# A change to a kernel

A Trainium2 kernel in Tile. Each change is traced through the code before it is run; then its result is given, and at the end why.

## The inputs

From the reference program:

~~~python
D_MODEL = 1024
BATCH = 1
SEQ = 512
DEPTH = 2
N_HEADS = 16
HEAD_DIM = D_MODEL // N_HEADS
D_FF = -(-8 * D_MODEL // (3 * 256)) * 256
N_A_LAYERS = DEPTH // 2
N_B_LAYERS = DEPTH - N_A_LAYERS
BLOCK = 128
ROPE_THETA = 10000.0
NORM_EPS = 1e-6
DILATED_BRANCHES = ((128, 1), (512, 4), (2048, 16))
N_A_LAYERS_2 = DEPTH // 2
N_B_LAYERS_2 = DEPTH - N_A_LAYERS_2
HG_HEADS = 8
HG_DIM = D_MODEL // HG_HEADS
HG_CHUNK = 32
SW_Q_HEADS = 16
SW_KV_HEADS = 4
SW_HEAD_DIM = D_MODEL // SW_Q_HEADS
SW_GROUP = SW_Q_HEADS // SW_KV_HEADS
SW_WINDOW = 128
REL_BUCKETS = 32
REL_MAX_DIST = 128
FFN_DIM = 2816
CONV_WIDTH = 3
ALPHA = (2.0 * DEPTH) ** 0.25
BETA = (8.0 * DEPTH) ** -0.25
LN_EPS = 1e-5
RMS_EPS = 1e-6
_drawn_inputs = setup_inputs
def setup_inputs(seed=0):
    out = dict(first_inputs(seed))
    for name, value in second_inputs(seed + 1).items():
        if name != "x":
            out[name + "_2"] = value
    return out
def setup_inputs(seed=0):
    import zlib
    import numpy as np
    out = dict(_drawn_inputs(seed))
    spreads = {}
    factors = {'norm_mix': 3.402,
     'norm_kv': 8.0,
     'norm_ffn': 3.038,
     'norm_final': 2.821,
     'hgrn_lb_logits_2': 4.947,
     'hgrn_gnorm_w_2': 29.438,
     'swa_sinks_2': 31.274,
     'rel_bias_2': 4.545,
     'ffn_conv_b_2': 8.0}
    for name, (base, spread) in spreads.items():
        noise = np.random.default_rng([zlib.crc32(name.encode()), seed]).standard_normal(out[name].shape)
        drawn = base * np.exp(spread * noise) if base else spread * noise
        out[name] = __import__('jax').numpy.asarray(drawn.astype(out[name].dtype))
    for name, factor in factors.items():
        out[name] = (out[name] * factor).astype(out[name].dtype)
    return out
~~~

## The kernel

This version passes the check below. Parts that the changes do not touch are left out, as marked.

~~~python
import math
import numpy as np
import concourse.bass as bass
from concourse import mybir
F32 = mybir.dt.float32
F32R = mybir.dt.float32r
I32 = mybir.dt.int32
U8 = mybir.dt.uint8
AF = mybir.ActivationFunctionType
ALU = mybir.AluOpType
PSUM = bass.MemoryType.PSUM
P = 128
# ... lines 13 to 23 left out
def plan():
    out = []
    def cols(w, m, ks=range(KT), gain=None):
        out.append((w, [(k, m) for k in ks], gain))
    def rows(w, c, gain=None):
        for k0 in (0, 4):
            out.append((w, [(k, cc) for k in range(k0, k0 + 4) for cc in (c, c + 1)], gain))
    def late_out(w):
        for m in range(8):
            cols(w, m, range(LATE))
        for m0 in range(0, 8, LATE_M):
            out.append((w, [(k, m) for m in range(m0, m0 + LATE_M) for k in range(LATE, KT)], None))
    def gated(wa, ca, wb, cb, wd):
        for f0, nf in CHUNKS:
            for f in range(f0, f0 + nf):
                cols(wa, ca + f)
                cols(wb, cb + f)
# ... lines 41 to 50 left out
    for s in range(4):
        for c in (0, 1):
            cols("kv", 2 * s + c, gain="norm_kv")
        for c in (0, 1):
            cols("q_b", 2 * s + c, gain="norm_mix1")
        rows("kv", 8 + 2 * s, gain="norm_kv")
# ... lines 57 to 89 left out
CONSTS = (("ident", 128), ("ntri", 128), ("causal", 128), ("cos", 512), ("sin", 512), ("lncount", 512),
          ("lvl", 7 * 64), ("hot", 384))
# ... lines 92 to 97 left out
def _shape_constants():
# ... lines 99 to 125 left out
    hot = np.zeros((33, 384))
    hot[np.where(ok, bucket, 0), np.arange(384)] = ok
    hot[32] = np.where(ok, 0.0, NEG)
    put("hot", hot)
    return c
def _lay_out(x, norm_mix, w_qkv_a, w_o_a, norm_kv, w_kv, w_q_b, w_o_b, norm_ffn, w_gate, w_up, w_down,
# ... lines 132 to 142 left out
    blocks = plan()
    w = np.zeros((len(blocks), P, 1024), np.float32)
    for i, (name, tiles, _) in enumerate(blocks):
        m = mats[name]
        for t, (k, c) in enumerate(tiles):
# ... lines 148 to 162 left out
    return {
        "xT": np.ascontiguousarray(x[0].T.reshape(KT, P, S).transpose(1, 0, 2)),
        "w": w, "vecs": v, "consts": _shape_constants(),
        "rel": np.ascontiguousarray(rel_bias_2), "sinks": np.ascontiguousarray(swa_sinks_2),
# ... lines 167 to 169 left out
        self.items, self.i = items, -1
    def next(self):
        self.i += 1
        return self.items[self.i % len(self.items)]
# ... lines 174 to 179 stand in the diff
        o, w = VOFF[name]
        return self.vecs[:, o:o + w] if j is None else self.vecs[:, o + j:o + j + 1]
    def load_const(self, tile, name, n=P):
        o, w = COFF[name]
        self.nc.gpsimd.dma_start(out=tile, in_=self.A["consts"][0:n, o:o + w])
    def w_dma(self, i):
        if i >= len(self.blocks):
            return
        nc, (name, tiles, gain) = self.nc, self.blocks[i]
        n = len(tiles) * P
        st = self.ring.tile([P, 1024], F32, name="wst", bufs=2)
        nc.sync.dma_start(out=st[:, 0:n], in_=self.A["w"][i, :, 0:n])
        if gain:
            k0 = tiles[0][0]
            nk = len(set(k for k, _ in tiles))
            g = self.vec(gain)[:, k0:k0 + nk]
            v = st[:, 0:n].rearrange("p (k c) -> p k c", k=nk)
            nc.gpsimd.tensor_tensor(out=v, in0=v, in1=g.unsqueeze(2).to_broadcast([P, nk, n // nk]), op=ALU.mult)
        self.staged[i] = st
    def w_split(self, i):
        if i >= len(self.blocks):
            return
        nc = self.nc
        n = len(self.blocks[i][1]) * P
        st = self.staged.pop(i)
        hi = self.ring.tile([P, 1024], F32R, name="whi", bufs=3)
        lo = self.ring.tile([P, 1024], F32R, name="wlo", bufs=3)
        nc.scalar.activation(out=hi[:, 0:n], in_=st[:, 0:n], func=AF.Copy)
# ... lines 208 to 213 stand in the diff
                self.n_dma += 1
            self.w_split(self.n_split)
            self.n_split += 1
# ... lines 217 to 223 stand in the diff
        self.w_ahead(i + ahead)
        return self.split.pop(i)
    def mm3(self, out, lh, ll, rh, rl, start):
        self.mm(out, lh, rh, start)
        self.mm(out, lh, rl, False)
        self.mm(out, ll, rh, False)
    def cols(self, name, ks, rhs, bank, evac, first=True):
        hi, lo = self.w_next(name)
        for t, k in enumerate(ks):
            c = slice(t * P, (t + 1) * P)
            self.mm3(bank, hi[:, c], lo[:, c], rhs[0][:, k, :], rhs[1][:, k, :], t == 0)
            if t % 4 == 3 and t + 1 < len(ks):
                yield
# ... lines 237 to 255 stand in the diff
            out = bank[:, 256 * (i % 2):256 * (i % 2) + 256]
            ts = slice(i * P, (i + 1) * P)
            for k in range(KT):
                hi, lo = wb[k // 4]
                c = slice((k % 4) * 256, (k % 4 + 1) * 256)
                xh, xl = lhs[0][:, k, ts], lhs[1][:, k, ts]
                self.mm(out, xh, hi[:, c], k == 0 and i % 2 == 0)
                self.mm(out, xl, hi[:, c], False)
                self.mm(out, xh, lo[:, c], False)
# ... lines 265 to 271 left out
    def late_b(self, name, rhs, banks, evac):
        nk = KT - LATE
        for m0 in range(0, 8, LATE_M):
            hi, lo = self.w_next(name)
            for j in range(LATE_M):
                bank = banks.next()
                for kk in range(nk):
                    t = nk * j + kk
                    c = slice(t * P, (t + 1) * P)
                    self.mm3(bank, hi[:, c], lo[:, c], rhs[0][:, LATE + kk, :], rhs[1][:, LATE + kk, :], kk == 0)
                evac(m0 + j, bank)
            yield
    def weave(self, lin, n_lin, side, n_side):
        done = 0
        for j in range(n_lin):
            next(lin, None)
            while done < n_side * (j + 1) // n_lin:
                next(side, None)
                done += 1
        run(lin)
# ... lines 292 to 304 stand in the diff
            nc.scalar.activation(out=self.acc, in_=src, func=AF.Square)
# ... lines 306 to 312 stand in the diff
    def rsqrt(self, y, v, t):
        ve = self.nc.vector
        ve.tensor_scalar(out=y.bitcast(I32), in0=v.bitcast(I32), scalar1=-0.5, scalar2=1597463007.0,
                         op0=ALU.mult, op1=ALU.add)
        for _ in range(3):
            ve.tensor_tensor(out=t, in0=y, in1=y, op=ALU.mult)
            ve.scalar_tensor_tensor(out=t, in0=t, scalar=-0.5, in1=v, op0=ALU.mult, op1=ALU.mult)
            ve.scalar_tensor_tensor(out=y, in0=t, scalar=1.5, in1=y, op0=ALU.add, op1=ALU.mult)
    def rms_stats(self):
        nc, bk, sm = self.nc, self.bank[7], self.small
        for i in range(4):
            self.mm(bk[:, 2 * i:2 * i + 2], self.acc[:, i * P:(i + 1) * P], self.ones[:, 0:2], i == 0)
        nc.vector.tensor_scalar(out=sm[:, 0:4], in0=bk[:, 0:8:2], scalar1=1.0 / 1024, scalar2=1e-6,
                                op0=ALU.mult, op1=ALU.add)
# ... lines 327 to 330 left out
    def rms_bcast(self):
        bk = self.bank[7]
        for i in range(4):
            self.mm(bk[:, i * P:(i + 1) * P], self.ones, self.dg[:, i, :], i == 0)
        self.nc.scalar.activation(out=self.r_bc, in_=bk, func=AF.Copy)
    def ln_part(self, m, bank, first):
        nc, x = self.nc, self.x[:, m, :]
        (self.add_alpha if first else self.add_res)(m, bank)
        if m == 0:
            self.mm(self.bank[7], self.mean_w, x, True)
        nc.vector.tensor_tensor(out=x, in0=x, in1=self.bank[7], op=ALU.subtract)
        if m == 0:
            nc.gpsimd.tensor_copy(out=self.acc1, in_=x)
        else:
            nc.gpsimd.tensor_tensor(out=self.acc1, in0=self.acc1, in1=x, op=ALU.add)
# ... lines 346 to 351 stand in the diff
            self.mm(bk[:, 4 * i + 2:4 * i + 4], self.acc[:, ts], self.ones[:, 0:2], False)
        nc.vector.tensor_scalar(out=sm, in0=bk[:, 0:16:2], scalar1=1.0 / 1024, scalar2=None, op0=ALU.mult)
        mu, ms, t, r = sm[:, 0:8:2], sm[:, 1:8:2], self.small2[:, 0:4], self.r_tok
        nc.vector.tensor_tensor(out=t, in0=mu, in1=mu, op=ALU.mult)
        nc.vector.scalar_tensor_tensor(out=ms, in0=ms, scalar=1e-5, in1=t, op0=ALU.add, op1=ALU.subtract)
        self.rsqrt(r, ms, t)
        nc.vector.tensor_tensor(out=mu, in0=mu, in1=r, op=ALU.mult)
        for i in range(4):
# ... lines 360 to 367 stand in the diff
        for i in range(4):
            self.mm(b2[:, i * P:(i + 1) * P], self.ones, self.dg2[:, i, :], i == 0)
        nc.scalar.activation(out=self.r_bc, in_=b2, func=AF.Copy)
        ts = {}
        def scale(m):
            t = ts[m] = self.tmp.tile([P, S], F32, name="sq", bufs=3)
            nc.vector.tensor_tensor(out=t, in0=self.x[:, m, :], in1=bk, op=ALU.mult)
            nc.gpsimd.tensor_tensor(out=t, in0=t, in1=self.r_bc, op=ALU.subtract)
        def affine(m):
            t = ts.pop(m)
            nc.scalar.activation(out=self.x[:, m, :], in_=t, func=AF.Identity, scale=self.vec(g, m), bias=self.vec(b, m))
            if split:
                nc.scalar.activation(out=self.xn[0][:, m, :], in_=t, func=AF.Identity, scale=self.vec(g, m),
                                     bias=self.vec(b, m))
                nc.vector.tensor_tensor(out=self.xn[1][:, m, :], in0=self.x[:, m, :],
                                        in1=self.xn[0][:, m, :].bitcast(F32), op=ALU.subtract)
            else:
                nc.sync.dma_start(out=self.out[:, m, :], in_=self.x[:, m, :])
        for m in range(KT + 2):
            if m < KT:
                scale(m)
            if m >= 2:
# ... lines 390 to 403 stand in the diff
        self.ident = f.tile([P, P], F32, name="ident")
        self.x = f.tile([P, KT, S], F32, name="x")
# ... lines 406 to 413 stand in the diff
        self.load_const(self.ident, "ident")
        self.ones = f.tile([P, P], F32, name="ones")
        nc.vector.memset(self.ones, 1.0)
        self.mean_w = f.tile([P, P], F32, name="mean_w")
# ... lines 418 to 420 left out
        self.acc = f.tile([P, S], F32, name="acc")
# ... lines 422 to 426 left out
    def setup2(self):
        nc, f = self.nc, self.fix
        self.lb = f.tile([P, 16], F32, name="lb")
        t = f.tile([P, 32], F32, name="lbt")
        l0, l1 = self.vec("lb0"), self.vec("lb1")
        nc.vector.tensor_tensor(out=t[:, 0:8], in0=l0, in1=l1, op=ALU.max)
        nc.vector.tensor_tensor(out=t[:, 8:16], in0=l0, in1=t[:, 0:8], op=ALU.subtract)
        nc.vector.tensor_tensor(out=t[:, 16:24], in0=l1, in1=t[:, 0:8], op=ALU.subtract)
        nc.scalar.activation(out=t[:, 8:24], in_=t[:, 8:24], func=AF.Exp)
        nc.vector.tensor_tensor(out=t[:, 24:32], in0=t[:, 8:16], in1=t[:, 16:24], op=ALU.add)
        nc.vector.reciprocal(out=t[:, 24:32], in_=t[:, 24:32])
        nc.vector.tensor_tensor(out=self.lb[:, 0:8], in0=t[:, 8:16], in1=t[:, 24:32], op=ALU.mult)
        nc.vector.tensor_scalar(out=self.lb[:, 8:16], in0=self.lb[:, 0:8], scalar1=-1.0, scalar2=1.0,
                                op0=ALU.mult, op1=ALU.add)
    def rel_setup(self):
        f = self.fix2
        self.acc1 = f.tile([P, S], F32, name="acc1")
        self.dg2 = f.tile([P, 4, P], F32, name="dg2")
        self.rel = f.tile([33, 16], F32, name="rel")
        self.hot = f.tile([33, 384], F32, name="hot")
        self.nc.vector.memset(self.rel, 1.0)
        self.nc.gpsimd.dma_start(out=self.rel[0:32, :], in_=self.A["rel"])
        self.load_const(self.hot, "hot", 33)
# ... lines 450 to 459 stand in the diff
    def stick(self):
        nc = self.nc
        lin, zr = Ring(self.bank[0:2]), Ring(self.bank[2:6])
        self.nc.scalar.preload_act_table_set("natural_log_exp_and_others")
        with self.tc.tile_pool(name="stick", bufs=1) as pool:
# ... lines 465 to 468 left out
            nc.vector.tensor_scalar(out=nones, in0=self.ones, scalar1=-1.0, scalar2=None, op0=ALU.mult)
# ... lines 470 to 475 left out
                def f(bank):
                    nc.vector.scalar_tensor_tensor(out=qkv[s][0][:, c, :], in0=bank, scalar=0.125, in1=self.r_bc,
                                                   op0=ALU.mult, op1=ALU.mult)
                return f
            def ev_k(s, c):
                def f(bank):
                    nc.vector.tensor_tensor(out=qkv[s][1][:, c, :], in0=bank, in1=self.r_bc, op=ALU.mult)
                return f
            def ev_v(s):
                def f(i, bank):
                    nc.scalar.activation(out=qkv[s][2][:, i, :], in_=bank, func=AF.Copy,
                                         scale=self.r_tok[:, i:i + 1])
# ... lines 488 to 509 left out
            def s1(p, u):
# ... lines 511 to 517 left out
                for n, (j, o0) in enumerate(UN[u]):
                    for h in (0, 1):
                        hs = slice(64 * h, 64 * h + 64)
                        self.mm(banks[h][:, o0:o0 + S - P * j], k[hs, c, P * j:P * j + P], q[hs, c, P * j:S], n == 0)
                for n, (j, o0) in enumerate(UN[u]):
                    for h in (0, 1):
                        self.mm(banks[h][:, o0:o0 + P], identr, causal, False)
                W, off = UW[u], UOFF[u]
                es = []
                for h in (0, 1):
                    e = pool.tile([P, S], F32, name="e", bufs=2)
                    nc.scalar.activation(out=e[:, 0:W], in_=banks[h][:, 0:W], func=AF.Abs)
                    nc.scalar.activation(out=e[:, 0:W], in_=e[:, 0:W], func=AF.Exp, scale=-1.0)
                    nc.scalar.activation(out=e[:, 0:W], in_=e[:, 0:W], func=AF.Ln, bias=1.0)
                    sp = pool.tile([P, S], F32, name="sp", bufs=2)
                    nc.vector.scalar_tensor_tensor(out=sp[:, 0:W], in0=banks[h][:, 0:W], scalar=0.0, in1=e[:, 0:W],
                                                   op0=ALU.max, op1=ALU.add)
                    hi, lo, _ = st[p][h]
                    nc.vector.tensor_copy(out=hi[:, off:off + W], in_=sp[:, 0:W])
                    nc.vector.tensor_tensor(out=lo[:, off:off + W], in0=sp[:, 0:W], in1=hi[:, off:off + W].bitcast(F32),
                                            op=ALU.subtract)
            def s2(p, u):
                banks = st.pop((p, u))
                W, off = UW[u], UOFF[u]
                for h in (0, 1):
                    for j, o0 in UN[u]:
                        for part in (0, 1):
                            sp = st[p][h][part]
                            n = S - P * j
                            self.mm(banks[h][:, o0:o0 + n], ntri, sp[:, JOFF[j]:JOFF[j] + n], False)
                            for jj in range(j + 1, 4):
                                n = S - P * jj
                                b0 = o0 + P * (jj - j)
                                self.mm(banks[h][:, b0:b0 + n], nones, sp[:, JOFF[jj]:JOFF[jj] + n], False)
                for h in (0, 1):
                    nc.scalar.activation(out=st[p][h][2][:, off:off + W], in_=banks[h][:, 0:W], func=AF.Exp)
            def s3(p):
                v = qkv[p // 2][2]
                ob = self.bank[6]
                for n, j in enumerate((0, 1, 2, 3)):
                    for h in (0, 1):
                        hv = (2 * (p % 2) + h) * 64
                        self.mm(ob[64 * h:64 * h + 64, P * j:S], v[:, j, hv:hv + 64],
                                st[p][h][2][:, JOFF[j]:JOFF[j] + S - P * j], n == 0)
                nc.scalar.activation(out=o[0][:, p, :], in_=ob, func=AF.Copy)
                nc.vector.tensor_tensor(out=o[1][:, p, :], in0=ob, in1=o[0][:, p, :].bitcast(F32), op=ALU.subtract)
# ... lines 564 to 586 left out
    def swiglu(self, l, gain_next):
        nc = self.nc
        lin = Ring(self.bank[0:6])
        with self.tc.tile_pool(name="ffn", bufs=1) as pool:
            h = (pool.tile([P, 8, S], F32R, name="hh"), pool.tile([P, 8, S], F32R, name="hl"))
            hold = {}
            def ev_g(bank):
                a = pool.tile([P, S], F32, name="a", bufs=2)
# ... lines 595 to 600 stand in the diff
                    nc.vector.tensor_tensor(out=b, in0=bank, in1=self.r_bc, op=ALU.mult)
                    nc.vector.tensor_tensor(out=b, in0=b, in1=hold["a"], op=ALU.mult)
                    self.split_act(h, i, b)
                return f
            for ci, (f0, nf) in enumerate(CHUNKS):
# ... lines 606 to 612 left out
                        run(self.cols(f"gate{l}", range(KT), self.xn, lin.next(), ev_g))
                        run(self.cols(f"up{l}", range(KT), self.xn, lin.next(), ev_u(i)))
                def ev(m):
                    def f(bank):
                        self.add_res(m, bank)
                        if ci == 2:
                            self.rms_prep(m, gain_next)
                    return f
                d = f"down{l}"
                run(self.cols_n((d, d), range(nf), h, (lin.next(), lin.next()), (ev(0), ev(1))))
                for m in range(2, 8):
                    run(self.cols(d, range(nf), h, lin.next(), ev(m)))
    def dilated(self):
        nc = self.nc
        lin, zr, tr = Ring(self.bank[0:2]), Ring(self.bank[2:4]), Ring(self.bank[4:6])
        with self.tc.tile_pool(name="dil", bufs=1) as pool:
            o = (pool.tile([P, KT, S], F32R, name="oh"), pool.tile([P, KT, S], F32R, name="ol"))
            cosr = pool.tile([P, S], F32, name="cosr")
            sinr = pool.tile([P, S], F32, name="sinr")
            lnc = pool.tile([P, S], F32, name="lnc")
# ... lines 633 to 640 left out
            def ev_rope(dst, c, scale):
                def f(bank):
                    d = dst[:, c, :]
                    t2 = pool.tile([P, S], F32, name="t2", bufs=2)
                    t3 = pool.tile([P, S], F32, name="t3", bufs=2)
                    nc.vector.scalar_tensor_tensor(out=t2, in0=bank, scalar=scale, in1=sinr, op0=ALU.mult, op1=ALU.mult)
                    for a in range(0, P, 32):
                        nc.sync.dma_start(out=t3[a:a + 32, :], in_=t2[a ^ 32:(a ^ 32) + 32, :])
                    nc.vector.scalar_tensor_tensor(out=d, in0=bank, scalar=scale, in1=cosr, op0=ALU.mult, op1=ALU.mult)
                    nc.gpsimd.tensor_tensor(out=d, in0=d, in1=t3, op=ALU.add)
                return f
            def ev_v(s):
                def f(i, bank):
                    nc.scalar.activation(out=qkv[s][2][:, i, :], in_=bank, func=AF.Copy,
                                         scale=self.r_tok[:, i:i + 1])
# ... lines 656 to 672 left out
            def d1(p, i):
# ... lines 674 to 678 left out
                for h in (0, 1):
                    hs = slice(64 * h, 64 * h + 64)
                    self.mm(banks[h][:, 0:W], q[hs, c, P * i:P * i + P], k[hs, c, 0:W], True)
                sm = pool.tile([P, 6], F32, name="sm", bufs=2)
                pr = [pool.tile([P, S], F32, name=f"pr{h}", bufs=LAG + 1) for h in (0, 1)]
                for h in (0, 1):
                    nc.vector.tensor_tensor_reduce(out=pr[h][:, 0:W], in0=banks[h][:, 0:W],
                                                   in1=lnc[:, 384 - P * i:S], scale=1.0, scalar=NEG,
                                                   op0=ALU.add, op1=ALU.max, accum_out=sm[:, h:h + 1])
# ... lines 688 to 696 left out
            def d2(p, i):
                pr = st.pop((p, i))
                for h in (0, 1):
                    bk = tr.next()
                    for j in range(i + 1):
                        nc.tensor.transpose(bk[:, P * j:P * j + P], pr[h][:, P * j:P * j + P], self.ident)
                    for j in range(i + 1):
                        c0 = WOFF[j] + P * (i - j)
                        dst, src = st[p][h][:, c0:c0 + P], bk[:, P * j:P * j + P]
                        if h:
                            nc.vector.tensor_copy(out=dst, in_=src)
                        else:
                            nc.scalar.activation(out=dst, in_=src, func=AF.Copy)
            def d3(p):
                v, ob = qkv[p // 2][2], self.bank[6]
                for j in range(4):
                    for h in (0, 1):
                        hv = (2 * (p % 2) + h) * 64
                        self.mm(ob[64 * h:64 * h + 64, P * j:S], v[:, j, hv:hv + 64],
                                st[p][h][:, WOFF[j]:WOFF[j] + S - P * j], j == 0)
                nc.scalar.activation(out=o[0][:, p, :], in_=ob, func=AF.Copy)
                nc.vector.tensor_tensor(out=o[1][:, p, :], in0=ob, in1=o[0][:, p, :].bitcast(F32), op=ALU.subtract)
# ... lines 719 to 739 left out
    def hgrn(self):
        nc = self.nc
        lin = Ring(self.bank[0:2])
        with self.tc.tile_pool(name="hgrn", bufs=1) as pool:
# ... lines 744 to 748 left out
            self.load_const(t[:, 0:448], "lvl")
            nc.vector.tensor_copy(out=lvl.rearrange("p a b -> p (a b)"), in_=t[:, 0:448])
            so = pool.tile([P, 8, P], F32, name="sd")
            nc.gpsimd.memset(so, 0.0)
# ... lines 753 to 758 stand in the diff
                    nc.scalar.activation(out=s_, in_=a, func=AF.Sigmoid)
                    nc.vector.tensor_tensor(out=hd[g]["q"][:, c, :], in0=a, in1=s_, op=ALU.mult)
                return f
# ... lines 762 to 767 stand in the diff
                    nc.scalar.activation(out=s_, in_=a, func=AF.Sigmoid)
                    nc.vector.tensor_scalar(out=hd[g]["t"][:, c, :], in0=s_, scalar1=self.lb[:, 8 + hh:9 + hh],
                                            scalar2=self.lb[:, hh:hh + 1], op0=ALU.mult, op1=ALU.add)
                    nc.vector.tensor_scalar(out=hd[g]["k"][:, c, :], in0=hd[g]["t"][:, c, :], scalar1=-1.0, scalar2=1.0,
                                            op0=ALU.mult, op1=ALU.add)
                return f
            def ev_v(g):
                def f(i, bank):
                    nc.scalar.activation(out=hd[g]["v"][:, i, :], in_=bank, func=AF.Copy,
                                         scale=self.r_tok[:, i:i + 1])
# ... lines 778 to 783 stand in the diff
                    nc.scalar.activation(out=s_, in_=a, func=AF.Sigmoid)
                    nc.vector.scalar_tensor_tensor(out=hd[g]["g"][:, c, :], in0=a, scalar=self.vec("gnorm"), in1=s_,
                                                   op0=ALU.mult, op1=ALU.mult)
                return f
# ... lines 788 to 810 left out
            def scan(g):
# ... lines 812 to 816 left out
                for h in (0, 1):
                    bk = ring.next()
                    for i in range(4):
                        ts = slice(P * i, P * i + P)
                        self.mm(bk[:, ts], k[:, h, ts], q[:, h, ts], i == 0)
                    nc.vector.copy_predicated(out=so[:, 4 * h:4 * h + 4, :], mask=eye.unsqueeze(1).to_broadcast([P, 4, P]),
                                              data=bk.rearrange("p (a b) -> p a b", a=4))
# ... lines 824 to 828 left out
                for l in range(9):
                    w = 1 << l
                    bk = ring.next()
                    if l < 7:
                        for h in (0, 1):
                            for i in range(4):
                                c0 = 256 * h + 64 * i
                                r = q[:, h, P * i:P * i + P].rearrange("p (b two w) -> p b two w", two=2, w=w)[:, :, 1, :]
                                self.mm(bk[:, c0:c0 + 64].rearrange("p (b w) -> p b w", w=w), k[:, h, P * i:P * i + P], r,
                                        h + i == 0)
                    elif l == 7:
                        for h in (0, 1):
                            for i in (0, 1):
                                c0 = 256 * h + P * i
                                self.mm(bk[:, c0:c0 + P], k[:, h, 256 * i:256 * i + P], q[:, h, 256 * i + P:256 * i + 256],
                                        h + i == 0)
                    else:
                        for h in (0, 1):
                            bk = ring.next()
                            for i in (0, 1):
                                self.mm(bk[:, 256 * i:256 * i + 256], k[:, h, P * i:P * i + P], q[:, h, 256:S], i == 0)
                            nc.scalar.activation(out=so2[:, h].rearrange("p b c -> p (b c)"), in_=bk, func=AF.Copy)
                    if l < 8:
# ... lines 852 to 855 left out
                        nc.gpsimd.tensor_tensor(out=kv[:, :, 0, :], in0=kv[:, :, 0, :],
                                                in1=tv[:, :, 1:2].to_broadcast([P, n, w]), op=ALU.mult)
                        nc.vector.tensor_tensor(out=qv[:, :, 1, :], in0=qv[:, :, 1, :],
                                                in1=tv[:, :, 0:1].to_broadcast([P, n, w]), op=ALU.mult)
# ... lines 860 to 862 left out
                    if l < 7:
                        nc.vector.copy_predicated(
                            out=so.rearrange("p a (b two w) -> p a b two w", two=2, w=w)[:, :, :, 1, :],
                            mask=lvl[:, l, :].rearrange("p (b w) -> p b w", w=w).unsqueeze(1).to_broadcast([P, 8, 64 // w, w]),
                            data=bk.rearrange("p (a b w) -> p a b w", a=8, w=w))
                    elif l == 7:
                        nc.scalar.activation(out=so1.rearrange("p a b c -> p (a b c)"), in_=bk, func=AF.Copy)
                    yield
                ob = [self.bank[6], self.bank[7]]
                for h in (0, 1):
                    vh = slice(P * h, P * h + P)
                    self.mm(ob[h][:, 0:P], v[:, 0, vh], so[:, 4 * h, :], True)
                    self.mm(ob[h][:, P:256], v[:, 0, vh], so1[:, h, 0, :], False)
                    self.mm(ob[h][:, 256:S], v[:, 0, vh], so2[:, h, 0, :], False)
                    self.mm(ob[h][:, P:256], v[:, 1, vh], so[:, 4 * h + 1, :], False)
                    self.mm(ob[h][:, 256:S], v[:, 1, vh], so2[:, h, 1, :], False)
                    self.mm(ob[h][:, 256:384], v[:, 2, vh], so[:, 4 * h + 2, :], False)
                    self.mm(ob[h][:, 384:S], v[:, 2, vh], so1[:, h, 1, :], False)
                    self.mm(ob[h][:, 384:S], v[:, 3, vh], so[:, 4 * h + 3, :], False)
                nrm = []
                for h in (0, 1):
                    sq = self.tmp.tile([P, S], F32, name="sq", bufs=3)
                    nc.scalar.activation(out=sq, in_=ob[h], func=AF.Square)
                    nrm.append(sq)
                yield
                bks = []
                for h in (0, 1):
                    bk = ring.next()
                    self.mm(bk, self.ones, nrm[h], True)
                    bks.append(bk)
                nc.scalar.preload_act_table_set("natural_log_exp_and_others")
                for h in (0, 1):
                    nc.scalar.activation(out=nrm[h], in_=bks[h], func=AF.Ln, scale=1.0 / P, bias=self.eps6)
                for h in (0, 1):
                    nc.scalar.activation(out=nrm[h], in_=nrm[h], func=AF.Exp, scale=-0.5)
                for h in (0, 1):
                    t = pool.tile([P, S], F32, name="a", bufs=2)
# ... lines 900 to 905 stand in the diff
                self.weave(group(g), 14, scan(g - 1), 12)
            self.weave(self.late_a("hg_out", o, lin, self.add_alpha), LATE_N, scan(3), 12)
            def fin(m, bank):
                self.ln_part(m, bank, False)
            run(self.late_b("hg_out", o, Ring(self.bank[0:6]), fin))
        self.layer_norm("ln_mix_g0", "ln_mix_b0", fill=lambda: self.rel_rows(range(4, 10)))
    def conv_ffn(self, l, last):
        nc = self.nc
        lin = Ring(self.bank[0:6])
        with self.tc.tile_pool(name="cffn", bufs=1) as pool:
            h = (pool.tile([P, 8, S], F32R, name="hh"), pool.tile([P, 8, S], F32R, name="hl"))
            hold = {}
            def conv(bank, f, name):
                t = pool.tile([P, S], F32, name=name, bufs=2)
                nc.scalar.activation(out=t, in_=bank, func=AF.Identity, scale=self.vec(f"cw{l}2", f), bias=self.vec(f"cb{l}", f))
                for tap, sh in ((1, 1), (0, 2)):
                    nc.vector.scalar_tensor_tensor(out=t[:, sh:S], in0=bank[:, 0:S - sh], scalar=self.vec(f"cw{l}{tap}", f),
                                                   in1=t[:, sh:S], op0=ALU.mult, op1=ALU.add)
                return t
# ... lines 925 to 930 stand in the diff
            def ev_b(f, i):
                def fn(bank):
                    t = conv(bank, FT + f, "b")
                    nc.vector.tensor_tensor(out=t, in0=t, in1=hold["a"], op=ALU.mult)
                    self.split_act(h, i, t)
                return fn
            for ci, (f0, nf) in enumerate(CHUNKS):
# ... lines 938 to 944 left out
                def ev(m):
                    def f(bank):
                        if ci == 2:
                            self.ln_part(m, bank, False)
                        else:
                            (self.add_alpha if ci == 0 else self.add_res)(m, bank)
                    return f
                d = f"fo{l}"
                run(self.cols_n((d, d), range(nf), h, (lin.next(), lin.next()), (ev(0), ev(1))))
                for m in range(2, 8):
                    run(self.cols(d, range(nf), h, lin.next(), ev(m)))
        self.layer_norm(f"ln_ffn_g{l}", f"ln_ffn_b{l}", split=not last,
                        fill=None if last else lambda: self.rel_rows(range(10, 16)))
    def window(self):
        nc = self.nc
        lin, zr, tr = Ring(self.bank[0:2]), Ring(self.bank[2:4]), Ring(self.bank[4:6])
        nc.scalar.preload_act_table_set("natural_log_exp_and_others")
        with self.tc.tile_pool(name="win", bufs=1) as pool:
            o = (pool.tile([P, KT, S], F32R, name="oh"), pool.tile([P, KT, S], F32R, name="ol"))
            bias = pool.tile([P, 16, 256], F32, name="bias")
            scr = self.A["rel_scratch"]
            for hh in range(16):
                src = bass.AP(tensor=scr.tensor, offset=scr[hh].offset + 127, ap=[[383, P], [1, 256]])
                nc.sync.dma_start(out=bias[:, hh, :], in_=src)
            sink = pool.tile([P, 16], F32, name="sink")
            nc.sync.dma_start(out=sink, in_=self.A["sinks"].to_broadcast([P, 16]))
# ... lines 971 to 973 left out
            def ev_k(c):
                def f(bank):
                    for n in (0, 1):
                        src = bank[64 * n:64 * n + 64, :]
                        nc.vector.tensor_copy(out=kd[0:64, 2 * c + n, :], in_=src)
                        nc.scalar.activation(out=kd[64:128, 2 * c + n, :], in_=src, func=AF.Copy)
                return f
            def ev_v(i, bank):
                nc.scalar.activation(out=v[:, i, :], in_=bank, func=AF.Copy)
            def ev_q(m):
                def f(bank):
                    qs[m] = pool.tile([P, S], F32, name="q", bufs=4)
                    nc.scalar.activation(out=qs[m], in_=bank, func=AF.Copy, scale=0.125)
                return f
            def d1(p, i):
# ... lines 989 to 994 left out
                for h in (0, 1):
                    hs = slice(64 * h, 64 * h + 64)
                    self.mm(banks[h][:, 0:W], q[hs, P * i:P * i + P], kd[hs, kv, P * j0:P * j0 + W], True)
                sm = pool.tile([P, 8], F32, name="sm", bufs=2)
                pr = [pool.tile([P, 256], F32, name=f"pr{h}", bufs=LAG + 1) for h in (0, 1)]
                for h in (0, 1):
                    nc.vector.tensor_tensor_reduce(out=pr[h][:, 0:W], in0=banks[h][:, 0:W],
                                                   in1=bias[:, 2 * p + h, 256 - W:256], scale=1.0, scalar=NEG,
                                                   op0=ALU.add, op1=ALU.max, accum_out=sm[:, h:h + 1])
# ... lines 1004 to 1006 left out
                nc.vector.tensor_tensor(out=sm[:, 6:8], in0=sk, in1=sm[:, 2:4], op=ALU.add)
# ... lines 1008 to 1011 left out
                nc.vector.tensor_tensor(out=sm[:, 4:6], in0=sm[:, 4:6], in1=sm[:, 6:8], op=ALU.add)
# ... lines 1013 to 1017 left out
            def d2(p, i):
                pr = st.pop((p, i))
                j0 = max(i - 1, 0)
                for h in (0, 1):
                    bk = tr.next()
                    for j in range(j0, i + 1):
                        a = P * (j - j0)
                        nc.tensor.transpose(bk[:, a:a + P], pr[h][:, a:a + P], self.ident)
                    for j in range(j0, i + 1):
                        a = P * (j - j0)
                        c0 = P * (i - j)
                        dst, src = st[p][h][:, j, c0:c0 + P], bk[:, a:a + P]
                        if h:
                            nc.vector.tensor_copy(out=dst, in_=src)
                        else:
                            nc.scalar.activation(out=dst, in_=src, func=AF.Copy)
            def d3(p):
                ob, kv = self.bank[6], p // 2
                for j in range(4):
                    n = min(256, S - P * j)
                    for h in (0, 1):
                        self.mm(ob[64 * h:64 * h + 64, P * j:P * j + n], v[:, j, 64 * kv:64 * kv + 64],
                                st[p][h][:, j, 0:n], j == 0)
                nc.scalar.activation(out=o[0][:, p, :], in_=ob, func=AF.Copy)
                nc.vector.tensor_tensor(out=o[1][:, p, :], in0=ob, in1=o[0][:, p, :].bitcast(F32), op=ALU.subtract)
# ... lines 1043 to 1062 left out
            run(self.late_b("swo", o, Ring(self.bank[0:6]), fin))
        self.layer_norm("ln_mix_g1", "ln_mix_b1")
    def build(self):
        tc, nc = self.tc, self.nc
        with tc.tile_pool(name="fix", bufs=1) as self.fix, tc.tile_pool(name="ring", bufs=3) as self.ring, \
# ... lines 1068 to 1077 stand in the diff
                        if name == self.stop and name != "ln_ffn1":
                            for m in range(KT):
                                nc.sync.dma_start(out=self.out[:, m, :], in_=self.x[:, m, :])
                            return True
                if block((("attn0", self.stick), ("ffn0", lambda: self.swiglu(0, None)), ("attn1", self.dilated),
# ... lines 1083 to 1088 stand in the diff
def run(g):
    for _ in g:
        pass
def kernel(**inputs):
    import concourse.bacc as bacc
# ... lines 1094 to 1097 left out
    A = {k[3:]: nc.dram_tensor(k, v.shape, mybir.dt.from_np(v.dtype), kind="ExternalInput").ap() for k, v in arrays.items()}
    out = nc.dram_tensor("out_0_dram", (P, KT, S), F32, kind="ExternalOutput").ap()
    with tile.TileContext(nc) as tc:
        with tc.tile_pool(name="dram", bufs=1, space=bass.MemoryType.DRAM) as dp:
            A["rel_scratch"] = dp.tile([16, P, 384], F32, name="rel_scratch")
            Prog(tc, A, out).build()
# ... lines 1104 to 1106 left out
~~~

## The check

Each version is built for the chip and then run in the instruction-level simulator with its race detector on. The run must end, and the outputs must be finite and agree with the reference within bounds. A version can fail by a data race, a semaphore race, a deadlock, NaN or inf, wrong values, a read of memory that it has not written, or a refusal by the build. The simulator fills memory that was never written with NaN and refuses most reads of bytes that still belong to an earlier tile. Tile gives a tile its slot at its first write; tiles of one tag take their slots in the order in which the code first writes them, while other ready work may be reordered; a deadlock over slots is found when the kernel is built. The race detector takes semaphore waits and drains, with what follows from them, as order. Queue order serves between TensorE's matmuls and transposes, except in the row-tile case below; on another engine it does not order a compute instruction's write after an earlier compute instruction's read, whatever the distance. It also counts as data races, when nothing orders them, two engines on one PSUM bank and 32-partition quadrant, reads included; two matmuls from different row tiles of one tiling mode into one bank and quadrant; and two Pool instructions in which different Q7 cores both read or both write the same 16 partitions, the cores being counted from each operand's start partition. A wait on an engine's compute instruction covers its earlier compute instructions. Most reads of SBUF or PSUM bytes last written under another tensor's name are refused, padding included.

## Change 1, to the kernel above

~~~diff
--- before.py
+++ after.py
@@ -174,6 +174,12 @@
 class Prog:
     def __init__(self, tc, A, out, stop=None):
         self.tc, self.nc, self.A, self.out, self.stop = tc, tc.nc, A, out, stop
+    def defer(self, f):
+        self.pend.append(f)
+    def flush(self):
+        pend, self.pend = self.pend, []
+        for f in pend:
+            f()
     def mm(self, out, l, r, start, stop=False):
         self.nc.tensor.matmul(out, lhsT=l, rhs=r, start=start, stop=True, skip_group_check=True)
     def vec(self, name, j=None):
@@ -208,6 +214,7 @@
         nc.vector.tensor_tensor(out=lo[:, 0:n], in0=st[:, 0:n], in1=hi[:, 0:n].bitcast(F32), op=ALU.subtract)
         self.split[i] = (hi, lo)
     def w_ahead(self, i):
+        i = min(i, len(self.blocks) - 1)
         while self.n_split <= i:
             while self.n_dma <= self.n_split + 1:
                 self.w_dma(self.n_dma)
@@ -217,7 +224,7 @@
         while self.n_dma <= i + 2:
             self.w_dma(self.n_dma)
             self.n_dma += 1
-    def w_next(self, name, ahead=1):
+    def w_next(self, name, ahead=2):
         i = self.wi
         self.wi += 1
         assert self.blocks[i][0] == name, (i, self.blocks[i][0], name)
@@ -237,19 +244,18 @@
         evac(bank)
         yield
     def cols_n(self, names, ks, rhs, banks, evacs, mid=None):
-        wa = [self.w_next(n, 0) for n in names]
+        wa = [self.w_next(n, 2 - j) for j, n in enumerate(names)]
         for t, k in enumerate(ks):
             c = slice(t * P, (t + 1) * P)
             for (hi, lo), bank in zip(wa, banks):
                 self.mm3(bank, hi[:, c], lo[:, c], rhs[0][:, k, :], rhs[1][:, k, :], t == 0)
             if mid and k == 6:
                 mid()
-        self.w_ahead(self.wi)
         for bank, evac in zip(banks, evacs):
             evac(bank)
         yield
     def rows(self, name, lhs, banks, evac):
-        wb = [self.w_next(name, 0), self.w_next(name, 1)]
+        wb = [self.w_next(name, 2), self.w_next(name, 1)]
         for i in range(4):
             if i % 2 == 0:
                 bank = banks.next()
@@ -292,13 +298,14 @@
         run(side)
     def split_act(self, dst, j, src, gain=None):
         nc = self.nc
+        hi, lo = dst[0][:, j, :], dst[1][:, j, :]
         if gain is None:
-            nc.scalar.activation(out=dst[0][:, j, :], in_=src, func=AF.Copy)
-            nc.vector.tensor_tensor(out=dst[1][:, j, :], in0=src, in1=dst[0][:, j, :].bitcast(F32), op=ALU.subtract)
+            nc.scalar.activation(out=hi, in_=src, func=AF.Copy)
+            self.defer(lambda: nc.vector.tensor_tensor(out=lo, in0=src, in1=hi.bitcast(F32), op=ALU.subtract))
         else:
-            nc.scalar.activation(out=dst[0][:, j, :], in_=src, func=AF.Copy, scale=gain)
-            nc.vector.scalar_tensor_tensor(out=dst[1][:, j, :], in0=src, scalar=gain, in1=dst[0][:, j, :].bitcast(F32),
-                                           op0=ALU.mult, op1=ALU.subtract)
+            nc.scalar.activation(out=hi, in_=src, func=AF.Copy, scale=gain)
+            self.defer(lambda: nc.vector.scalar_tensor_tensor(out=lo, in0=src, scalar=gain, in1=hi.bitcast(F32),
+                                                              op0=ALU.mult, op1=ALU.subtract))
     def square_sum(self, m, src, eng):
         nc = self.nc
         if m == 0:
@@ -306,7 +313,7 @@
         else:
             sq = self.tmp.tile([P, S], F32, name="sq", bufs=3)
             nc.scalar.activation(out=sq, in_=src, func=AF.Square)
-            eng.tensor_tensor(out=self.acc, in0=self.acc, in1=sq, op=ALU.add)
+            self.defer(lambda: eng.tensor_tensor(out=self.acc, in0=self.acc, in1=sq, op=ALU.add))
     def rms_prep(self, m, gain):
         self.split_act(self.xn, m, self.x[:, m, :], self.vec(gain, m) if gain else None)
         self.square_sum(m, self.x[:, m, :], self.nc.gpsimd)
@@ -346,6 +353,9 @@
         self.square_sum(m, x, nc.vector)
     def layer_norm(self, g, b, split=True, fill=None):
         nc, bk, sm = self.nc, self.bank[7], self.small
+        self.flush()
+        if fill:
+            fill()
         for i in range(4):
             ts = slice(i * P, (i + 1) * P)
             self.mm(bk[:, 4 * i:4 * i + 2], self.acc1[:, ts], self.ones[:, 0:2], i == 0)
@@ -360,8 +370,6 @@
             nc.vector.tensor_scalar(out=self.dg[:, i, :], in0=self.ident, scalar1=r[:, i:i + 1], scalar2=None, op0=ALU.mult)
             nc.gpsimd.tensor_scalar(out=self.dg2[:, i, :], in0=self.ident, scalar1=mu[:, i:i + 1], scalar2=None,
                                     op0=ALU.mult)
-        if fill:
-            fill()
         b2 = self.bank[6]
         for i in range(4):
             self.mm(bk[:, i * P:(i + 1) * P], self.ones, self.dg[:, i, :], i == 0)
@@ -390,14 +398,16 @@
                 affine(m - 2)
     def add_res(self, m, bank):
         self.nc.vector.tensor_tensor(out=self.x[:, m, :], in0=self.x[:, m, :], in1=bank, op=ALU.add)
+        self.flush()
     def add_alpha(self, m, bank):
         self.nc.vector.scalar_tensor_tensor(out=self.x[:, m, :], in0=self.x[:, m, :], scalar=ALPHA, in1=bank,
                                             op0=ALU.mult, op1=ALU.add)
+        self.flush()
     def setup(self):
         nc, tc, A = self.nc, self.tc, self.A
         self.blocks = plan()
         self.wi = self.n_dma = self.n_split = 0
-        self.staged, self.split = {}, {}
+        self.staged, self.split, self.pend = {}, {}, []
         f = self.fix
         self.bank = [self.ps.tile([P, S], F32, name=f"bank{i}") for i in range(8)]
         self.vecs = f.tile([P, NVEC], F32, name="vecs")
@@ -406,8 +416,8 @@
         self.xn = (f.tile([P, KT, S], F32R, name="xh"), f.tile([P, KT, S], F32R, name="xl"))
         nc.scalar.dma_start(out=self.vecs, in_=A["vecs"])
         for k in range(KT):
-            (nc.sync if k % 2 else nc.scalar).dma_start(out=self.x[:, k, :], in_=A["xT"][:, k, :])
-            if k == 1:
+            nc.scalar.dma_start(out=self.x[:, k, :], in_=A["xT"][:, k, :])
+            if k == 0:
                 self.w_dma(0)
                 self.w_dma(1)
                 self.n_dma = 2
@@ -450,10 +460,8 @@
     def rel_rows(self, heads):
         nc = self.nc
         for h in heads:
-            lt = self.fix2.tile([33, P], F32, name="rel_l", bufs=2)
-            nc.vector.tensor_scalar(out=lt, in0=self.ones[0:33, :], scalar1=self.rel[:, h:h + 1], scalar2=None, op0=ALU.mult)
             bk = self.bank[2 + h % 4]
-            self.mm(bk[:, 0:384], lt, self.hot, True)
+            self.mm(bk[:, 0:384], self.rel[:, h:h + 1].to_broadcast([33, P]), self.hot, True)
             r = self.fix2.tile([P, 384], F32, name="rel_r", bufs=2)
             nc.scalar.activation(out=r, in_=bk[:, 0:384], func=AF.Copy)
             nc.sync.dma_start(out=self.A["rel_scratch"][h], in_=r)
@@ -595,6 +603,7 @@
                 nc.vector.tensor_tensor(out=a, in0=bank, in1=self.r_bc, op=ALU.mult)
                 nc.scalar.activation(out=a, in_=a, func=AF.Silu)
                 hold["a"] = a
+                self.flush()
             def ev_u(i):
                 def f(bank):
                     b = pool.tile([P, S], F32, name="b", bufs=2)
@@ -753,6 +762,7 @@
             hd = {}
             def ev_q(g, c):
                 def f(bank):
+                    self.flush()
                     a = pool.tile([P, S], F32, name="a", bufs=2)
                     s_ = pool.tile([P, S], F32, name="s", bufs=1)
                     nc.vector.tensor_tensor(out=a, in0=bank, in1=self.r_bc, op=ALU.mult)
@@ -762,6 +772,7 @@
             def ev_f(g, c):
                 hh = 2 * g + c
                 def f(bank):
+                    self.flush()
                     a = pool.tile([P, S], F32, name="a", bufs=2)
                     s_ = pool.tile([P, S], F32, name="s", bufs=1)
                     nc.vector.tensor_tensor(out=a, in0=bank, in1=self.r_bc, op=ALU.mult)
@@ -778,6 +789,7 @@
                 return f
             def ev_g(g, c):
                 def f(bank):
+                    self.flush()
                     a = pool.tile([P, S], F32, name="a", bufs=2)
                     s_ = pool.tile([P, S], F32, name="s", bufs=1)
                     nc.vector.tensor_tensor(out=a, in0=bank, in1=self.r_bc, op=ALU.mult)
@@ -900,6 +912,7 @@
                     nc.vector.tensor_tensor(out=t, in0=ob[h], in1=nrm[h], op=ALU.mult)
                     nc.vector.tensor_tensor(out=t, in0=t, in1=d["g"][:, h, :], op=ALU.mult)
                     self.split_act(o, 2 * g + h, t)
+                self.flush()
                 yield
             run(group(0))
             for g in range(1, 4):
@@ -925,6 +938,7 @@
             def ev_a(f):
                 def fn(bank):
                     t = conv(bank, f, "a")
+                    self.flush()
                     nc.scalar.activation(out=t, in_=t, func=AF.Silu)
                     hold["a"] = t
                 return fn
@@ -1068,10 +1082,13 @@
                 tc.tile_pool(name="tmp", bufs=2) as self.tmp, tc.tile_pool(name="ps", bufs=1, space=PSUM) as self.ps:
             with tc.manual_schedule():
                 self.setup()
-                nc.scalar.preload_act_table_set("natural_log_exp_and_others")
                 for m in range(KT):
+                    if m < 3:
+                        self.w_ahead(m)
                     self.rms_prep(m, "norm_mix0")
-                self.setup2()
+                    if m:
+                        self.flush()
+                self.flush()
                 def block(parts):
                     for name, f in parts:
                         f()
@@ -1083,6 +1100,7 @@
                           ("ffn1", lambda: self.swiglu(1, "norm_final")))):
                     return
                 with tc.tile_pool(name="fix2", bufs=1) as self.fix2:
+                    self.setup2()
                     self.rel_setup()
                     block((("ln_mix0", self.hgrn), ("ln_ffn0", lambda: self.conv_ffn(0, False)), ("ln_mix1", self.window),
                            ("ln_ffn1", lambda: self.conv_ffn(1, True))))
~~~

### Trace

1. The hunks, in order.
- `defer`/`flush`: a new list `self.pend` of closures.
- `w_ahead`: the index is clamped to the last block. `w_next` now defaults to `ahead=2`. Tags `whi`/`wlo` (3 slots) and `wst` (2) are touched.
- `cols_n`: aheads become 2, 1, ..., and the closing `w_ahead` is removed. `rows` uses 2, 1.
- `split_act`: the `lo` write is deferred. `square_sum`: the add into `acc` is deferred for m > 0.
- `layer_norm`: flushes first, and `fill` moves ahead of the bank 7 matmuls.
- `add_res`, `add_alpha`: flush at the end. `setup` creates `pend`, and the x loads all go on the scalar queue.
- `rel_rows`: the stationary operand is a broadcast of `self.rel[:, h:h+1]`; tag `rel_l` is gone.
- Flushes in `ev_g` of swiglu, in hgrn's `ev_q`, `ev_f` and `ev_g`, at the end of `scan`, and in `ev_a` of conv.
- `build`: weight splits are woven into the first norm, one preload goes, and `setup2` moves inside `fix2`.

2. Do three weight slots hold the deeper look-ahead? `cols` at block i calls `w_ahead(i + 2)`, so blocks i, i+1, i+2 are live. Splitting i+2 reuses the slot of i-1, whose matmuls were all emitted before this `w_next`. With two names, `cols_n` calls `w_ahead(i+2)` twice, again three blocks. `rows` behaves the same. Three slots are enough.

3. `wst` with 2 slots: `setup` loads 0 and 1. `w_ahead(0)` splits 0, then `while self.n_dma <= i + 2` loads 2 into block 0's slot, leaving 1 and 2 staged. `w_ahead(1)` splits 1 and loads 3; `w_ahead(2)` splits 2 and loads 4. Each load follows, in code, the split that frees its slot. At the end the clamp makes i at most len-1; `w_split(len-1)` finds its staged tile, and `w_dma` returns beyond the list.

4. Initial norm: m = 0 defers its `lo`, and `square_sum(0)` takes its other branch. At m = 1 the loop flushes after `rms_prep(1)`, emitting lo 0, lo 1 and the add. m = 7 flushes, and a last `flush` finds nothing. All of `xn[1]` and `acc` exist before attention.

5. `rel_rows`: the operand is [33, 128] with a zero free step, partitions 0 to 32, matching `self.hot` on K = 33. Row 32 of `rel` holds 1.0 from the memset, as it did in `lt`. Both are F32 in SBUF. Values are the same. It uses banks 2 to 5, while `layer_norm` starts with bank 7, so the moved `fill` meets no open group there.

6. `setup2`: `self.lb` is first written inside `fix2`, before `hgrn` reads it. Its tiles come from `fix`, which is open throughout. Whether allocating from the outer pool after other pools were opened costs anything is not decided by the printed lines; the names are written before use.

7. Does every deferred write land before its reader? For `rms_prep` in a down projection, m = 2: `add_res(2)` flushes what m = 1 left, then `rms_prep(2)` leaves its own. For m = 7, `rms_prep(7)` leaves lo 7 and the `acc` add pending, and no later `add_res` comes in that phase.

8. Follow that into swiglu 0, after the attention's last evacuation. The first evacuation there, `ev_g`, reads `self.r_bc` in its first instruction and flushes only at its last line. `rms_stats` reads `self.acc` and has no flush, `rms_bcast` has none, and `cols_n` has none around `mid()`. If the attention evacuation ends in `rms_prep(7)`, as its place suggests (lines 564 to 586 are left out), the sum of squares lacks one eighth of the channels and `xn[1][:, 7, :]` is stale. That would give finite wrong values; a part of it rests on unseen lines.

9. Now `h` in swiglu, most of whose lines are printed. `ev_u(i)` calls `self.split_act(h, i, b)`, so `h[0][:, i, :]` is written at once and `h[1][:, i, :]` is queued. For i = 0, the next gate's `ev_g` flushes, so lo 0 is written. A middle trip, i = 3, is flushed by the gate of i = 4.

10. The last trip, i = nf - 1 of chunk 0, has no gate after it. The next emitted work is `run(self.cols_n((d, d), range(nf), h, ...))`. Its `w_next` calls do not flush. Its loop runs `mm3` for every k up to nf - 1, and the second product reads `rhs[1][:, k, :]`, which is `h[1][:, nf-1, :]`. Only after all of those does `evac(bank)` reach `add_res`, whose `self.flush()` emits the write.

11. Could anything else have written that slice? `hl` is a fresh tile of pool `ffn`, and this is chunk 0, so no earlier trip wrote index nf - 1. Tile derives dependencies from emitted order: the read comes first in code, so no wait for the later write exists; the later write is held behind the read instead. The tile has its slot from lo 0, so the build has no missing slot to object to. The matmul therefore reads bytes that are unwritten under this name, possibly bytes of the `stick` pool just closed.

12. The same shape in `conv_ffn`: `ev_b` queues the last lo, and `cols_n` for `fo{l}` reads it before any flush. It comes later. In `scan`, by contrast, `self.flush()` follows both `split_act` calls, so `o` is complete before `late_a` and `late_b`; and `layer_norm` flushes before reading `acc`.

13. Weighing: the missing `acc` term would only bend values, checked at the end of the run. The read of `h[1][:, nf-1, :]` in the first down projection is certain on every schedule and stops earlier. If those bytes were untouched, the cause is still a read before the first write. The forecast is a read of memory that this tile never wrote.

Verdict before the run: it reads memory that it has not written, or goes out of bounds (chance of passing: 3 in 100).

### Result

The version read memory that it had not written, or went out of bounds.

~~~text
RuntimeError: Attempt to read data for sbuf tensor hl_2488 (id: 315) accessed memory that's potentially conflicting with
  - ol_172 (line 473, 
~~~

## Trying a fix

Step 10 found it: `hl_2488` is the `hl` half of `h`, read before its deferred write; `ol_172` (line 473, message cut there) is the earlier owner. The pending list must be emitted before `cols_n` reads, likewise in `conv_ffn` (step 12), and after `rms_prep`'s last channel block (steps 7, 8).

~~~diff
--- before.py
+++ after.py
@@ -245,4 +245,5 @@
         yield
     def cols_n(self, names, ks, rhs, banks, evacs, mid=None):
+        self.flush()
         wa = [self.w_next(n, 2 - j) for j, n in enumerate(names)]
         for t, k in enumerate(ks):
@@ -318,4 +319,6 @@
         self.split_act(self.xn, m, self.x[:, m, :], self.vec(gain, m) if gain else None)
         self.square_sum(m, self.x[:, m, :], self.nc.gpsimd)
+        if m == KT - 1:
+            self.flush()
     def rsqrt(self, y, v, t):
         ve = self.nc.vector
~~~

The flush in `cols_n` emits the last `lo` before any down or `fo` product, and the one in `rms_prep` completes `xn[1]` and `acc` before the next phase. No tile or slot is added, and each closure runs earlier than before, so its source is still live. The remaining risk is what the early stop hid: the broadcast stationary operand in `rel_rows`, the moved `setup2`, or an unseen reader in the left-out lines. These look sound, so a pass is likely. Chance of passing: 85 in 100.

The patched version passed the check.

The run confirms the two flushes together, though not on a chip; no run tested the `rms_prep` hunk alone. The need for that hunk after the attention block rests on left-out lines. The patch cures the fault and gives up the deferral only for last trips. A flush before each `d =` line would also serve `h`. The forecast's "each closure runs earlier than before" is false: middle trips still flush in `ev_g`, `ev_a` or `add_res`.

## Why change 1 failed

The deciding rule comes from the code and the check: a read emitted before its writer gets no wait on it, and most reads of bytes that still belong to an earlier tile, this matmul's among them, are refused. Before the change, `split_act` emitted the `lo` write at once, so it always stood ahead of `cols_n`.

A chip would be harmed too: by the code, the down projection would multiply old bytes in place of the low part.

The trace in hindsight. Steps 10 and 11 decided it, and the message confirms the guess in step 11 that the bytes may belong to the closed `stick` pool. Step 12 overstates one thing: `scan(3)` is woven with `late_a`, so `o` is not complete before `late_a`; its last two heads are written and flushed by the end of that weave, before `late_b`. Step 8's second fault, `rms_prep(7)` left pending after the attention block, rested on left-out lines; the first run stopped at the `hl` read and does not settle it. The patched version flushes inside `rms_prep(7)`, which removes that fault if the attention block ends there, and covers step 7 after the down projections. Step 12's fault in `conv_ffn` was not reached in the failing run; the flush in `cols_n` covers it as well. Step 6 left the outer-pool allocation in `setup2` open; the patched version keeps it and passes.

To carry over. When a change queues a tile's write to be emitted at a later flush, check for each queued write, the one of a loop's last trip above all, that a flush is emitted before its first reader; a flush in the evacuation that follows that reader comes too late.
